# A change to a kernel

A Trainium2 kernel in raw Bass. Each change is traced through the code before it is run; then its result is given, and at the end why.

## The inputs

From the reference program:

~~~python
D_MODEL = 1024
BATCH = 1
SEQ = 512
DEPTH = 4
N_MIXERS = 3
EPS = 1e-6
N_GLA = (DEPTH + 2) // 3
N_SGU = (DEPTH + 1) // 3
N_FOX = DEPTH // 3
GLA_HEADS = 4
GLA_DK = D_MODEL // (2 * GLA_HEADS)
GLA_DV = D_MODEL // GLA_HEADS
GLA_KD = GLA_HEADS * GLA_DK
GLA_VD = GLA_HEADS * GLA_DV
GLA_RANK = 16
GLA_NORMALIZER = 16.0
GLA_CHUNK = 64
GLA_IN = 2 * GLA_KD + 2 * GLA_VD + GLA_RANK
SGU_WIDTH = D_MODEL
SGU_GROUPS = 4
SGU_GDIM = SGU_WIDTH // SGU_GROUPS
SGU_CHUNK = 128
SGU_IN = 3 * SGU_WIDTH
FOX_HEADS = 16
FOX_DH = 64
FOX_AD = FOX_HEADS * FOX_DH
FOX_BLOCK = 128
FOX_IN = 4 * FOX_AD + FOX_HEADS
FORGET_BIAS_INIT = 2.0
DEPTH_2 = 2
N_MIXERS_2 = 2
NEG_INF = -1e30
MIX_WIDTH = D_MODEL
TOK_WIDTH = 3 * MIX_WIDTH // 4
MEM_WIDTH = MIX_WIDTH // 4
DILATED_GROUPS = ((128, 1), (512, 4), (2048, 16))
ATT_HEAD_DIM = 64
ATT_HEADS = TOK_WIDTH // ATT_HEAD_DIM
HEADS_PER_GROUP = ATT_HEADS // len(DILATED_GROUPS)
BAND_BLOCK = 64
REL_BUCKETS = 32
REL_MAX_DIST = 1024
def setup_inputs(seed=0):
    out = dict(first_inputs(seed))
    for name, value in second_inputs(seed + 1).items():
        if name != "x":
            out[name + "_2"] = value
    return out
def setup_inputs(seed=0):
    import zlib
    import numpy as np
    out = dict(_drawn_inputs(seed))
    spreads = {}
    factors = {'fox_b_f': 75.176, 'dn_out_norm_2': 19.72, 'fox_g_q': 3.718, 'fox_g_k': 3.915}
    for name, (base, spread) in spreads.items():
        noise = np.random.default_rng([zlib.crc32(name.encode()), seed]).standard_normal(out[name].shape)
        drawn = base * np.exp(spread * noise) if base else spread * noise
        out[name] = jnp.asarray(drawn.astype(out[name].dtype))
    for name, factor in factors.items():
        out[name] = (out[name] * factor).astype(out[name].dtype)
    return out
~~~

## The kernel

This version passes the check below. Parts that the changes do not touch are left out, as marked.

~~~python
import itertools
from contextlib import ExitStack
import concourse.bass as bass
from concourse import mybir
F32 = mybir.dt.float32
F32R = mybir.dt.float32r
I8 = mybir.dt.int8
BF16 = mybir.dt.bfloat16
ALU = mybir.AluOpType
ACT = mybir.ActivationFunctionType
AX = mybir.AxisListType.X
P = 128
S = 512
TT = S // P
D = 1024
KT = D // P
# ... lines 17 to 24 left out
LEVELS = [1, 2, 4, 8, 16, 32, 64]
SG, SGD = 4, 256
FH, FD = 16, 64
AH, AHG = 12, 4
# ... lines 29 to 31 left out
MH, MD, ML = 4, 64, 256
NH = 6
# ... lines 34 to 41 left out
def program(nc, io, out):
    ctx = ExitStack()
    with ctx:
# ... lines 45 to 50 left out
        PS = ctx.enter_context(nc.psum_tensor("PS", [P, 8, 512], F32))
        x = sb("x", [P, TT, D])
        with nc.sbuf_tensor("hT_a", [P, KT, S], F32) as hT_a, nc.sbuf_tensor("hT_b", [P, KT, S], F32) as hT_b:
            pass
        hT_hi = sb("hT_hi", [P, KT, S], F32R)
        hT_lo = sb("hT_lo", [P, KT, S], F32R)
        with nc.sbuf_tensor("w_raw", [P, NS, CK, BW], F32) as w_raw:
# ... lines 58 to 71 left out
        with nc.sbuf_tensor("tmp_r", [P, 2, BW], F32R) as tmp_r, nc.sbuf_tensor("ajunk_r", [P, BW], F32R) as ajunk_r:
# ... lines 73 to 89 left out
        def then_dve(ins):
            own["dve"] += 1
            ins.then_inc(dve_own, 1)
            nc.vector.wait_ge(dve_own, own["dve"])
# ... lines 94 to 159 left out
        def dve_feed(upto):
            for n in range(fed.dve, min(upto + 1, len(chunks))):
                m = width(n)
                nc.vector.wait_ge(w_hidone, n + 1)
                nc.vector.tensor_tensor(w_lo[:, n % NS, :, 0:m], w_raw[:, n % NS, :, 0:m],
                                        w_hi[:, n % NS, :, 0:m].bitcast(F32), ALU.subtract).then_inc(w_lodone, 1)
# ... lines 166 to 182 left out
        def pe_block(b, forms, a_hi, a_lo, act_ready=None):
# ... lines 184 to 212 left out
        def small_dve(n, m):
# ... lines 214 to 217 left out
            nc.vector.tensor_tensor(small_lo[:, :, 0:m], small_raw[:, :, 0:m],
                                    small_hi[:, :, 0:m].bitcast(F32), ALU.subtract).then_inc(small.split, 1)
        def small_project(n, m, bank=1):
# ... lines 221 to 441 left out
                                               in1=by4(vcol("pre", KT * s)), op0=ALU.add, op1=ALU.mult).then_inc(modc_done, 1)
        operand_split = sem("operand_split")
        trans = sig("trans", "out sd sdx xn tr ev sp")
# ... lines 445 to 450 stand in the diff
        def pre_act_rows(q, xw, src, nt):
            for t in range(nt):
                nc.scalar.wait_ge(*xw(t))
# ... lines 454 to 469 left out
        def pre_dve_cols(q, a_hi, a_lo, nt):
            for k in range(KT):
                nc.vector.wait_ge(q.pre.hf, q.kb + k + 1)
                then_dve(nc.vector.tensor_copy(a_hi[:, k, :], hf[:, k % 2, 0:nt * P]))
                nc.vector.tensor_tensor(a_lo[:, k, :], hf[:, k % 2, 0:nt * P], a_hi[:, k, :].bitcast(F32),
                                        ALU.subtract).then_inc(q.pre.split, 1)
# ... lines 476 to 483 left out
        def trans_pe(cur, nxt, L):
# ... lines 485 to 492 left out
            def out_half(t, h):
                for e, (n, c) in enumerate(cur.ob.win[h]):
                    if t == 0:
                        t_.wait_ge(w_lodone, n + 1)
                        if cur.out_ready:
                            t_.wait_ge(*cur.out_ready(c))
# ... lines 499 to 508 left out
            if cur:
                early = cur.ob.body[0:4 if cur.mid else 2]
                ready, late = (z.before for z in sorted(cur.ob.half, key=lambda z: z.before.ev))
                for e, (n, h, c) in enumerate(cur.ob.body):
                    t_.wait_ge(w_lodone, n + 1)
                    if cur.out_ready:
                        t_.wait_ge(*cur.out_ready(c))
                    if e == 0:
                        t_.wait_ge(ps_evac, ready.ev)
                    if e >= len(early):
                        for t in range(TT):
# ... lines 520 to 526 stand in the diff
                        if cur.mid:
                            cur.mid()
                    if e == len(early) - 1:
                        if cur.mid:
                            if L < DEPTH:
# ... lines 532 to 539 stand in the diff
                    for h in range(2):
                        out_half(t, h)
                        if nxt and t >= 2 and h == 0:
# ... lines 543 to 545 left out
            if not cur:
# ... lines 547 to 592 left out
        def trans_act(cur, nxt, L):
            a = nc.scalar
            n0 = TT * L
            def squares(t):
                if t < TT - 1:
                    a.wait_ge(trans.out, (TT - 1) * (L - 1) + t + 1)
                else:
                    a.wait_ge(w_used, cur.ob.last + 1)
# ... lines 601 to 658 left out
        def trans_dve(cur, nxt, L):
            v = nc.vector
            n0 = TT * L
            def post(t):
                n = n0 - TT + t
                y = (nxt.xn if nxt else tail_junk)[:, t, :]
                if t == 0:
                    v.wait_ge(*cur.g_ready)
# ... lines 667 to 678 left out
            def split(t):
# ... lines 680 to 683 left out
                v.tensor_tensor(hT_lo[:, :, ts], th, hT_hi[:, :, ts].bitcast(F32), ALU.subtract).then_inc(trans.sp, 1)
# ... lines 685 to 714 left out
        def gla_layer(i, j):
# ... lines 716 to 764 left out
            def pe():
# ... lines 766 to 784 left out
                def finish():
                    pe_.wait_ge(q.szd, KT * (j + 1))
                    pe_mod(i + 1, (2, 3, 1))
# ... lines 788 to 937 left out
            def pool():
                p = nc.gpsimd
                pool_mod(i + 1, 28)
                for h, g in heads:
                    p.wait_ge(q.b_done, g + 1)
                    bt = b_(h).rearrange("p (t s) -> p t s", t=TT)
                    for l in range(NE):
# ... lines 945 to 953 left out
                        if l == 0:
                            p.tensor_tensor(e.rearrange("p (t s) -> p t s", t=TT),
                                            bt[:, :, P - 1:P].to_broadcast([P, TT, P]), bt, ALU.subtract).then_inc(q.e, 1)
# ... lines 957 to 962 left out
                        p.tensor_tensor(ev[:, :, 0, :], ref, bv[:, :, 0, :], ALU.subtract).then_inc(q.e, 1)
# ... lines 964 to 968 left out
            def dve():
# ... lines 970 to 1011 left out
                for h, g in heads:
                    def copy_level(l):
                        c = NE * g + l
                        v.wait_ge(*((q.pe_e, c + 1) if l else (q.dg, g + 1)))
                        mask = ident[:].bitcast(mybir.dt.int32) if l == 0 else lvl[:, l - 1, :]
# ... lines 1017 to 1072 left out
        def sgu_layer(i, j):
# ... lines 1074 to 1102 left out
            def pe():
# ... lines 1104 to 1116 left out
                def finish():
                    pe_mod(i + 1, (0, 1, 2))
# ... lines 1119 to 1143 left out
            def act():
                a = nc.scalar
                for n, b in enumerate(wb):
                    act_feed(ahead(b))
                    a.wait_ge(w_used, b.last + 1)
                    src = PS[:, bank_set(b):bank_set(b) + 4, :]
                    if b in (V0, V1):
                        a.activation(r.v[:, :, n * BW:(n + 1) * BW], src, ACT.Gelu_apprx_tanh).then_inc(ps_evac, 1)
                    elif b in (U0, U1):
                        f = 0 if b is U0 else 4
                        a.activation(r.usT[:, f:f + 4, :], src, ACT.Gelu_apprx_tanh).then_inc(ps_evac, 1)
                    else:
                        if b is Z1:
                            a.wait_ge(q.us, 1)
                        a.activation(r.zt[:], src, ACT.Silu).then_inc(ps_evac, 1)
                    if b is V1:
                        a.wait_ge(q.st_done, 1)
                        a.activation(r.rs[:], r.mv[:, :, 1], ACT.Sqrt).then_inc(q.lsd, 1)
            def pool():
                def mask():
# ... lines 1164 to 1236 left out
        su = sig("su", "sc ttr ex scl pt pts pv po")
        fox_s = sig("fox", "cols lz f1 F_done flat FR0 FR1 FR2 FR3 cm cmb bones")
        def norm_heads(base, n_tiles, per, bank, banks, sums, sq, tile, gain, rows_at, spread):
            nr = per * n_tiles
            W = P // per
            rr, rhi, rlo = (z[0:nr] for z in rows_at)
            def pe():
                t_ = nc.tensor
                for n in range(n_tiles):
                    t_.wait_ge(lens.sq, base.sq + n + 1)
                    t_.matmul(PS[0:nr, bank, :], sums[:, nr - per * n:2 * nr - per * n], sq(n), start=n == 0,
                              stop=n == n_tiles - 1).then_inc(lens.sum, 1)
                t_.wait_ge(lens.rows, base.rows + 1)
                for n in range(n_tiles):
                    if n >= 2:
                        t_.wait_ge(lens.nrm, base.nrm + n - 1)
                    t_.matmul(PS[:, banks[n % 2], :], spread(n), rhi, start=True, stop=False)
                    t_.matmul(PS[:, banks[n % 2], :], spread(n), rlo, start=False, stop=True).then_inc(lens.sum, 1)
            def act(src):
                for n in range(n_tiles):
                    if n >= 2:
                        nc.scalar.wait_ge(lens.sum, base.sum + n - 1)
                    nc.scalar.activation(sq(n), src(n), ACT.Square, scale=float(W) ** -0.5 if per == 2 else 1.0).then_inc(lens.sq, 1)
                nc.scalar.wait_ge(lens.sum, base.sum + n_tiles)
                nc.scalar.activation(rr, PS[0:nr, bank, :], ACT.Sqrt, bias=eps[0:nr]).then_inc(lens.root, 1)
            def dve():
                v = nc.vector
                v.wait_ge(lens.root, base.root + 1)
                then_dve(v.reciprocal(rr, rr))
                then_dve(v.tensor_copy(rhi, rr))
                v.tensor_tensor(rlo, rr, rhi.bitcast(F32), ALU.subtract).then_inc(lens.rows, 1)
                for n in range(n_tiles):
                    v.wait_ge(lens.sum, base.sum + n_tiles + n + 1)
                    v.scalar_tensor_tensor(out=tile(n), in0=tile(n), scalar=gain(n), in1=PS[:, banks[n % 2], :],
                                           op0=ALU.mult, op1=ALU.mult).then_inc(lens.nrm, 1)
            return Group(pe=pe, act=act, dve=dve)
        def fox_layer(i, j):
# ... lines 1274 to 1280 left out
            r = region(f"fox{j}", qT=([P, KT, S],), kT=([P, KT, S],), v=([P, TT, D],), szT=([P, KT, S],),
                       FR=([P, 4, S],), cm=([P, P],),
                       mask=([P, P], BF16), unit=([P, P], BF16), sums=([P, 4 * FH],), gains=([P, 8],),
# ... lines 1284 to 1289 left out
            sq = [r.szT[:, n, :] for n in range(4, 8)] + [Pb[:, 0, :], Pb[:, 1, :], PT[:, 1, :], root]
# ... lines 1291 to 1328 left out
            def pe():
# ... lines 1330 to 1370 left out
                def finish():
                    pe_mod(i + 1, (0, 1, 2))
# ... lines 1373 to 1548 left out
        def softmax_units(units, u0, s0, p0, buf):
# ... lines 1550 to 1553 left out
            def pe(gate, late=None, between=None):
# ... lines 1555 to 1559 left out
                def turn(w):
                    t_.wait_ge(*((su.scl, w.norm_n) if w.norm else (su.ex, w.u + 1)))
                    if w.u >= 2:
                        t_.wait_ge(su.pts, w.u - 1)
                    for k in range(w.n // P):
                        mm = t_.transpose(PS[:, 3 + w.u % 2, k * P:(k + 1) * P], Pb[:, w.u % 3, k * P:(k + 1) * P], ident[:])
                    mm.then_inc(su.pt, 1)
                def values(w):
                    t_.wait_ge(su.pts, w.u + 1)
                    if w.first and w.pair >= 2:
                        t_.wait_ge(su.po, w.pair - 1)
# ... lines 1571 to 1574 left out
                    mm.then_inc(su.pv, 1)
# ... lines 1576 to 1591 left out
            def act(out_view, between=None):
                a = nc.scalar
                def evac(w):
                    a.wait_ge(su.pt, w.u + 1)
                    if w.u >= 2:
                        a.wait_ge(su.pv, w.u - 1)
                    a.activation(PT[:, w.u % 2, 0:w.n], PS[:, 3 + w.u % 2, 0:w.n], ACT.Copy).then_inc(su.pts, 1)
                def take(w):
                    a.wait_ge(su.pv, w.u + 1)
                    dst, src = out_view(w, PS[:, 5 + w.pair % 2, :])
                    a.activation(dst, src, ACT.Copy).then_inc(su.po, 1)
                for u, w in enumerate(units):
                    a.wait_ge(su.ttr, w.u + 1)
                    p = Pb[:, w.u % 3, 0:w.n]
                    a.activation(p, p, ACT.Exp, scale=-1.0, bias=w.nm, accum_out=w.den).then_inc(su.ex, 1)
                    if u >= 1:
                        evac(units[u - 1])
                    if u >= 2 and units[u - 2].last:
                        take(units[u - 2])
                    if between:
                        between(u)
                evac(units[-1])
                if units[-2].last:
                    take(units[-2])
                take(units[-1])
            def dve(between=None):
                v = nc.vector
                def scale(w):
                    if not w.norm:
                        return
                    v.wait_ge(su.ex, w.u + 1)
                    then_dve(v.reciprocal(w.rd, w.den))
                    p = Pb[:, w.u % 3, 0:w.n]
                    v.tensor_scalar(p, p, w.rd, None, ALU.mult).then_inc(su.scl, 1)
                for u, w in enumerate(units):
                    v.wait_ge(su.sc, w.u + 1)
                    if w.u >= 3:
                        v.wait_ge(su.pt, w.u - 2)
                    v.tensor_tensor_reduce(out=Pb[:, w.u % 3, 0:w.n], in0=PS[:, w.u % 3, 0:w.n], in1=w.bias, scale=-1.0,
                                           scalar=-NEG, op0=ALU.add, op1=ALU.min, accum_out=w.nm).then_inc(su.ttr, 1)
                    if u >= 1:
                        scale(units[u - 1])
                    if between:
                        between(u)
                scale(units[-1])
# ... lines 1637 to 1651 left out
        def att_layer(l):
# ... lines 1653 to 1656 left out
            r = region("att", qk=([P, 12, S],), v=([P, TT, 3 * AHG * 64],), qm=([P, 2, S],), mk=([P, 2, ML],),
                       mv=([P, 2, ML],), B0=([P, AHG, 3 * P],), B1=([P, AHG, P],), B2=([P, AHG, P],), zero=([P, ML],),
                       oT=([P, KT, S],), P=([P, 3, 3 * P],), PT=([P, 2, 3 * P],), nd=([P, 2, AH, TT],), W=([P, TT, AH],), own=([P, TT],),
# ... lines 1660 to 1689 left out
            for pair in range(AH // 2):
                for t, e in itertools.product(range(TT), range(2)):
# ... lines 1692 to 1694 left out
                    if g == 0:
# ... lines 1696 to 1698 left out
                        tiles = range(lo, hi)
                    else:
                        k = ORDER[g](r.qk[rows, 6 + h // 2, :], t)
                        bias = (r.B1, r.B2)[g - 1][:, hh, :]
                        tiles = (t,)
# ... lines 1704 to 1735 left out
            def pe():
# ... lines 1737 to 1782 left out
                def natural_order():
                    for t in range(TT):
                        mm = t_.matmul(PS[:, 7, 64 * t:64 * t + 64], hf[:, 1, t * P:(t + 1) * P], r.nd[:, :, AHG:AH, :], start=True, stop=True)
                    mm.then_inc(q.rt, 1)
# ... lines 1787 to 1796 left out
                def between(u):
                    if u in FILL_AT:
                        fill(*FILL_AT[u])
                    if u == 17:
                        t_.wait_ge(*fill_taken(3))
                    if u == NU - 2:
                        t_.wait_ge(*fill_taken(5))
                    if u == NU - 1:
                        t_.wait_ge(*fill_taken(6))
                    if u == NU + 1:
                        t_.wait_ge(*fill_taken(7))
                        natural_order()
                    if u >= NU + 6 and u % 2 == 0:
                        weight_rows((u - NU - 6) // 2)
                t_.wait_ge(q.ready, 2)
                soft.pe([(ps_evac, qk2.ev), (q.toe, 16 * AH)], (ps_evac, v0.ev), between)
                t_.wait_ge(su.po, AH // 2 + 2)
                t_.wait_ge(q.wb, AH // 2)
            def act():
# ... lines 1816 to 1854 left out
                def between(u):
                    if u in TAKE_AT:
                        fill_take(TAKE_AT[u])
                    if u in FEED_AT:
                        act_feed(FEED_AT[u])
                    if u == NU + 3:
                        a.wait_ge(q.e1, 1)
                        a.activation(r.Ex, r.Ex, ACT.Exp, scale=-1.0).then_inc(q.e2, 1)
# ... lines 1863 to 1870 left out
            def dve():
# ... lines 1872 to 1881 left out
                def lowest():
                    v.wait_ge(q.rt, 1)
# ... lines 1884 to 1906 left out
                def gate(n):
                    v.wait_ge(q.wrow, n + 1)
                    v.wait_ge(su.po, n + 1)
                    v.tensor_tensor(hf[:, n % 2, :], PS[:, 7, :], r.oT[:, n, :], ALU.mult).then_inc(q.wb, 1)
                    v.wait_ge(q.wb, n + 1)
                    then_dve(v.tensor_copy(hT_hi[:, n, :], hf[:, n % 2, :]))
                    v.tensor_tensor(hT_lo[:, n, :], hf[:, n % 2, :], hT_hi[:, n, :].bitcast(F32), ALU.subtract).then_inc(q.os, 1)
                def between(u):
                    if u - 1 in FEED_AT:
                        dve_feed(FEED_AT[u - 1])
                    if u == NU + 3:
                        lowest()
                    if u == NU + 4:
                        weights()
                        v.wait_ge(w_used, qm.last + 1)
                    if u >= NU + 8 and u % 2 == 0:
                        gate((u - NU - 8) // 2)
# ... lines 1924 to 1926 left out
                for n in (6, 7):
                    v.wait_ge(su.po, n + 1)
                    then_dve(v.tensor_copy(hT_hi[:, n, :], r.oT[:, n, :]))
                    v.tensor_tensor(hT_lo[:, n, :], r.oT[:, n, :], hT_hi[:, n, :].bitcast(F32), ALU.subtract).then_inc(q.os, 1)
            return Group(q=q, load=load, pe=pe, act=act, pool=pool, dve=dve)
        ffn_s = sig("ffn", "sg hid")
        def ffn_layer(l, m):
# ... lines 1934 to 1949 left out
            def pe():
                for b in wb[1:]:
                    pe_block(b, T_forms(b), hT_hi, hT_lo)
            def act():
                a = nc.scalar
                for n, b in enumerate(wb):
                    act_feed(ahead(b))
                    a.wait_ge(w_used, b.last + 1)
                    if n:
                        a.wait_ge(ps_evac, wb[n - 1].ev)
                    dst, src = evac_pair(b, 0, 2, r.sg[:])
                    a.activation(dst, src, ACT.Silu).then_inc(q.sg, 1)
            def pool():
                pool_gain(l, io["norm_ffn_post_2"][m:m + 1])
            def dve():
                v = nc.vector
                for n, b in enumerate(wb):
                    dve_feed(ahead(b))
                    v.wait_ge(q.sg, NB * m + n + 1)
                    if m + n:
                        v.wait_ge(q.hid, NB * m + n)
                    dst, src = evac_pair(b, 2, 4, hf)
                    v.tensor_tensor(dst, evac_pair(b, 0, 2, r.sg[:])[0], src, ALU.mult).then_inc(ps_evac, 1)
                    v.wait_ge(ps_evac, b.ev)
                    hi = r.hi[:, 2 * n:2 * n + 2, :]
                    then_dve(v.tensor_copy(hi, hf[:]))
                    v.tensor_tensor(r.lo[:, 2 * n:2 * n + 2, :], hf[:], hi.bitcast(F32), ALU.subtract).then_inc(q.hid, 1)
# ... lines 1977 to 1987 left out
        def dn_layer(l):
            q = sig("dn", "conv gdve gact gcol mask prep eg D Dx nt at "
                    "vte qg ti head root ve rm free")
            UN = FH * TT + AH * TT + 2 * MH * TT
            B = Group(xm=UN, pc=UN, xe=UN, te=UN, tm=UN, ym=UN, ve=0, sd=FH * TT + 2 * MH * TT,
# ... lines 1993 to 2004 left out
            HP = NH
            NL = len(LEVELS)
            r, f_, m_, d_ = overlays(
                "dn", dict(qkvT=([P, 3 * HP, S],), szT=([P, HP, S],), oT=([P, 2, S],), low=([P, TT, 24],),
                           par=([P, 2, 12],), z=([P, TT, 12],), g=([P, TT, 12],), beta=([P, TT, 12],), nbeta=([P, TT, 12],),
                           G=([P, 2, TT, NH],), nE=([P, 2, TT, NH],), L=([P, TT, 12],), eL=([P, TT, 12],),
                           kd=([P, TT, 12],), tri=([P, 2, P],), cm=([P, 2, P],), zr=([P, P], F32R), sums=([P, 64],),
                           ss=([P, TT, NH],), rk=([P, TT, NH],), bq=([P, TT, NH],)),
                dict(xn=([P, 2, D],), raw=([P, 2, D],)),
# ... lines 2014 to 2021 stand in the diff
            q.xn = region("dnx", xn=([P, TT, D],)).xn
            mem_raw, mem_n = f_.raw[:], f_.xn[:]
            tile = lambda n: r.qkvT[:, HP * (n % 2) + n // 2, :]
            as_tile = lambda z: z.rearrange("p a m -> p (a m)")
            sq = [m_.squares[:, n, :] for n in range(4)] + [r.oT[:, n, :] for n in range(2)] + [hf[:, n, :] for n in range(2)] + \
# ... lines 2027 to 2032 left out
            wb = [add_block(w, [(0, 5 * BW, BW)], halves=True)] + project(w, [BW * c for c in range(5)]) + \
                 [add_block(w, [(0, 3096, 256)])]
            kv = add_block(io["mem_w_kv_2"][1], [(0, 0, BW)])
# ... lines 2036 to 2042 stand in the diff
            mem = softmax_units(mu, FH * TT + AH * TT + MH * TT, FH * TT + MH * TT, 8, Group(P=m_.P, PT=m_.PT, st=None))
            def load():
                small_load(3, g_small, 24)
                for n in range(wb[0].first, ob.first + NS):
                    sp_chunk(n)
                nc.sync.wait_ge(q.grows, 2)
                nc.sync.dma_start(gather[:, :], rows48).then_inc(q.gflat, 16)
                nc.sync.wait_ge(q.gflat, 32)
                for n in range(NH):
# ... lines 2052 to 2061 left out
            def mixed(a, lv, c, n=1):
# ... lines 2063 to 2065 left out
                return bass.AP(at.tensor, at.offset, [list(at.ap[0])] + chunk + [[2 * s, P // (2 * s)], [S + s, 2], [1, s]])
            def nth(h, lv, g):
                return 2 * ((NL - 1) * h + lv - 1) + g + 1
            def moved(h, lv, g):
                return 2 * (NL - 2) * h + 2 * (lv - 1) + g + 1
# ... lines 2071 to 2077 stand in the diff
                TTh, Tm, NT = d_.TT[:, h % 2], Tms[h % 2], NTs[h % 2]
                if hop < 2:
                    if lv == 1:
                        t_.wait_ge(q.pc, joined(h, 0))
                    else:
                        t_.wait_ge(q.pm, B.pm + moved(h, lv - 1, g))
                    for c in (2 * g, 2 * g + 1):
                        mm = t_.matmul(PS[:, g, P * (c % 2):P * (c % 2) + P], NT[:, cs(c)], mixed(Tm, lv, c), start=True, stop=True)
                    mm.then_inc(q.xm, 1)
                else:
                    t_.wait_ge(q.xe, B.xe + nth(h, lv, g))
                    Xg = lambda c: X[:, g, P * (c % 2):P * (c % 2) + P]
                    if lv < NL - 1:
                        Lg = lambda c: Lm[:, g, P * (c % 2):P * (c % 2) + P]
                        for c in (2 * g, 2 * g + 1):
                            mm = t_.matmul(PS[:, 2 + g, P * (c % 2):P * (c % 2) + P], Lg(c), Xg(c), start=True, stop=True)
                    else:
                        t_.wait_ge(q.pc, joined(h, lv - 1, g))
# ... lines 2096 to 2101 left out
            def products_pe(n, m):
                t_ = nc.tensor
                if m == 0 and n >= 3:
                    t_.wait_ge(q.free, n - 2)
                for c in range(TT):
                    mm = t_.matmul(PS[:, (7, 4)[m], cs(c)], r.qkvT[:, HP + n, cs(c)], r.qkvT[:, (HP + n, n)[m], cs(c)], start=True, stop=True)
                mm.then_inc(q.prep, 1)
# ... lines 2109 to 2115 left out
            def turn_pe(k):
                t_ = nc.tensor
                t_.wait_ge(q.root, 4 * k + 4)
                if k < NH - 2:
                    t_.wait_ge(q.te, B.te + k + 3)
                for c in range(TT):
                    mm = t_.transpose(PS[:, 7, cs(c)], d_.sq[:, cs(c)], ident[:])
                mm.then_inc(q.head, 1)
# ... lines 2124 to 2129 left out
            def recur_pe(h, c, hop):
                t_ = nc.tensor
                for d in range(2):
# ... lines 2133 to 2135 left out
                    if hop == 0:
# ... lines 2137 to 2142 left out
                        if c:
                            t_.wait_ge(q.sd, B.sd + j + 1)
                            t_.matmul(PS[:, 4 + d, 0:P], r.qkvT[:, HP + h, cc], d_.S[:, d, :], start=True, stop=True).then_inc(q.rm, 1)
                            qg = r.qkvT[:, h, cc] if d == 0 else d_.qg[:, h % 2, cc]
                            t_.matmul(PS[:, 6, cc], qg, d_.S[:, d, :], start=False, stop=False)
                    elif hop == 1:
                        if c:
                            t_.wait_ge(q.rr, B.rr + j + 1)
                        elif d == 0:
                            t_.wait_ge(q.pc, joined(h, NL - 1, 1))
                            t_.wait_ge(q.at, 2 * h + 2)
                            t_.wait_ge(q.kte, B.kte + h + 1)
                        rhs = d_.r[:, d, :] if c else d_.v[:, h % 2, cc]
                        t_.matmul(PS[:, 4 + d, P:2 * P], d_.TT[:, h % 2, 1 - d, cc], rhs, start=True, stop=True).then_inc(q.vm, 1)
                    else:
                        t_.wait_ge(q.ve, B.ve + i + 1)
                        if c < TT - 1:
                            kd = r.qkvT[:, 2 * HP + h, cc] if d == 0 else d_.ks[:, h % 2, cc]
                            t_.matmul(PS[:, 4 + d, 2 * P:3 * P], kd, d_.vn[:, d, :], start=True, stop=True).then_inc(q.sm, 1)
# ... lines 2162 to 2164 left out
            def pe():
# ... lines 2166 to 2183 left out
                t_.wait_ge(q.mask, 1)
                t_.wait_ge(lens.sq, L0 + 2 * NH)
                for n in range(2 * NH):
                    z, m = 32 * (n % 4), n // 4
                    t_.matmul(PS[z:z + 32, 3, :], r.sums[:, 32 - m:64 - m], sq[n], start=m == 0, stop=m == 2).then_inc(lens.sum, 1)
# ... lines 2189 to 2201 left out
                for c in range(TT):
                    mm = t_.transpose(PS[:, 2, cs(c)], sq[0][:, cs(c)], ident[:])
# ... lines 2204 to 2206 left out
                t_.wait_ge(q.gdve, 3)
                t_.wait_ge(q.mask, 4)
                for d in range(2):
                    t_.matmul(PS[:, 7, 24 * d:24 * d + 24], r.tri[:, d, :], r.g[:, :, NH * d:NH * d + NH], start=True, stop=True)
# ... lines 2211 to 2221 stand in the diff
                for h in range(NH + 1):
                    n = h + 1
                    for lv in range(1, NL):
                        for hop in range(4):
                            if h < NH:
# ... lines 2227 to 2229 left out
                            if h >= 2 and lv == 1 and hop == 1:
                                turn_pe(h - 2)
                            if n < NH:
                                if lv == 4 and hop == 2:
                                    products_pe(n, 0)
                                if lv == 5 and hop == 1:
                                    products_pe(n, 1)
                                    rows_pe(n, 0)
                                if lv == 6 and hop == 1:
# ... lines 2239 to 2247 stand in the diff
                a = nc.scalar
                for n, b in zip(kinds, wb):
                    if n == 6:
                        a.wait_ge(lens.sum, 2 * L0 + 2 * NH)
                        a.activation(sq[0], PS[:, 3, :], ACT.Copy).then_inc(lens.rows, 1)
# ... lines 2253 to 2271 left out
                    if n == 2:
                        a.wait_ge(ps_evac, b.ev)
                        a.wait_ge(mem_x.split, 2 * KT)
                        for m in range(2 * NH):
                            a.activation(sq[m], tile(m), ACT.Square).then_inc(lens.sq, 1)
                a.wait_ge(q.gdve, 2)
# ... lines 2278 to 2288 left out
                a.wait_ge(q.gdve, 4)
                a.activation(r.ss[:], r.ss[:], ACT.Sqrt)
                a.wait_ge(q.gdve, 5)
                a.activation(r.eL[:], r.L[:], ACT.Exp)
                a.activation(r.nE[:], r.G[:], ACT.Exp)
# ... lines 2294 to 2301 stand in the diff
                    if n:
# ... lines 2303 to 2308 stand in the diff
                        ins = a.activation(d_.v[:, n % 2, cs(c)], PS[:, 5, cs(c)], ACT.Identity, scale=r.ss[:, c, n:n + 1])
                    ins.then_inc(q.vte, 1)
                def upright_act(n):
                    a.wait_ge(q.tm, B.tm + n + 1)
                    a.wait_ge(q.at, 2 * n + 1)
                    a.activation(Ms[n % 2], PS[:, 7, :], ACT.Copy).then_inc(q.te, 1)
                def keys_act(n):
                    a.wait_ge(q.prep, 4 * n + 4)
                    for d in range(2):
                        kd = (r.qkvT[:, 2 * HP + n, :], d_.ks[:, n % 2, :])[d]
                        for c in range(TT):
                            ins = a.activation(kd[:, cs(c)], PS[:, 5, cs(c)], ACT.Identity,
                                               scale=r.kd[:, c, NH * d + n:NH * d + n + 1])
                    ins.then_inc(q.kte, 1)
                def recur_act(k, step):
                    for d in range(2):
                        c = step if d == 0 else TT - 1 - step
# ... lines 2326 to 2333 stand in the diff
                for h in range(NH + 1):
                    n = h + 1
                    for lv in range(1, NL):
                        if h < NH:
                            for g in range(2):
                                if lv < NL - 1:
                                    a.wait_ge(q.pc, joined(h, lv - 1, g))
                                    a.activation(Lm[:, g, :], mixed(d_.TT[:, h % 2], lv, 2 * g, 2), ACT.Copy)
                                a.wait_ge(q.xm, B.xm + nth(h, lv, g))
# ... lines 2343 to 2353 left out
                        if h and lv == 5:
                            a.wait_ge(q.root, 4 * h - 2)
                            a.activation(d_.rt[:], d_.rt[:], ACT.Sqrt).then_inc(q.root, 1)
                        if h and lv == TT:
                            a.wait_ge(q.head, 2 * h - 1)
                            if h > 1:
                                a.wait_ge(q.os, B.os + h - 1)
# ... lines 2361 to 2364 left out
            def pool():
# ... lines 2366 to 2374 left out
                p.memset(m_.mst[:], 0.0).then_inc(q.mask, 1)
# ... lines 2376 to 2378 left out
                ins.then_inc(q.mask, 1)
                for d, sgn in ((0, 1), (1, -1)):
# ... lines 2381 to 2384 left out
                    p.affine_select(out=r.cm[:, d, :], in_=r.cm[:, d, :], compare_op=ALU.is_ge, fill=NEG, base=0,
                                    pattern=[[sgn, P]], channel_multiplier=-sgn).then_inc(q.mask, 1)
                p.wait_ge(su.po, 10)
                for n in range(NH):
                    if n >= 2:
                        p.wait_ge(q.xm, B.xm + nth(n - 2, NL - 1, 1))
# ... lines 2391 to 2401 left out
                    p.tensor_tensor(d_.qg[:, n % 2, :], d_.eb[:], r.qkvT[:, n, :], ALU.mult).then_inc(q.qg, 1)
# ... lines 2403 to 2405 left out
            def dve():
# ... lines 2407 to 2409 left out
                for n, b in zip(kinds, wb):
# ... lines 2411 to 2421 left out
                    tiles = 4 if n < 4 else 2
                    for tap in (2, 0, 1, 3, 4):
                        o = tap - CONV // 2
                        lo, hi = max(0, -o), S - max(0, o)
                        for j in range(tiles):
# ... lines 2427 to 2432 left out
                            else:
                                v.wait_ge(q.conv, step - tiles + 1)
# ... lines 2435 to 2442 left out
                for d in range(2):
                    v.tensor_tensor(r.z[:, :, NH * d:NH * d + NH], r.low[:, :, 12 * d:12 * d + NH],
                                    r.par[:, 1:2, NH * d:NH * d + NH].to_broadcast([P, TT, NH]), ALU.add).then_inc(q.gdve, 1)
# ... lines 2446 to 2448 left out
                v.scalar_tensor_tensor(out=r.g[:], in0=r.g[:], scalar=-1.0, in1=r.par[:, 0:1, :].to_broadcast([P, TT, 12]),
                                       op0=ALU.mult, op1=ALU.mult).then_inc(q.gdve, 1)
# ... lines 2451 to 2457 left out
                for d in range(2):
                    ins = v.tensor_tensor(r.beta[:, :, NH * d:NH * d + NH], r.beta[:, :, NH * d:NH * d + NH], r.rk[:], ALU.mult)
                then_dve(ins)
                v.tensor_scalar(r.nbeta[:], r.beta[:], -1.0, None, ALU.mult).then_inc(q.gdve, 1)
                v.wait_ge(q.gcol, 1)
                v.tensor_copy(r.G[:].rearrange("p d t h -> p (d t h)"), PS[:, 7, 0:48])
                then_dve(v.tensor_copy(r.L[:].rearrange("p t h -> p (t h)"), PS[:, 7, 48:96]))
                for d in range(2):
                    ins = v.tensor_tensor(r.kd[:, :, NH * d:NH * d + NH], r.L[:, :, NH * d:NH * d + NH], r.G[:, d, :, :], ALU.subtract)
# ... lines 2467 to 2474 stand in the diff
                    for c in range(TT):
                        ins = v.scalar_tensor_tensor(out=decay(n, d)[:, cs(c)], in0=gr(n, d)[:, cs(c)],
                                                     scalar=r.G[:, d, c, n:n + 1], in1=r.cm[:, d, :],
                                                     op0=ALU.subtract, op1=ALU.add)
                    ins.then_inc(q.D, 1)
                def weigh_dve(n, d):
                    W = NTs[n % 2]
                    v.wait_ge(q.Dx, 2 * n + d + 1)
                    for c in range(TT):
                        if d == 0:
                            ins = v.tensor_scalar(W[:, cs(c)], decay(n, 0)[:, cs(c)], r.nbeta[:, c, n:n + 1], None, ALU.mult)
                        else:
                            ins = v.scalar_tensor_tensor(out=W[:, cs(c)], in0=decay(n, 1)[:, cs(c)],
                                                         scalar=r.nbeta[:, c, NH + n:NH + n + 1], in1=W[:, cs(c)],
                                                         op0=ALU.mult, op1=ALU.add)
                    then_dve(ins)
# ... lines 2491 to 2496 stand in the diff
                        v.tensor_tensor(d_.AT[:, n % 2, d, :], decay(n, d), PS[:, 4, :], ALU.mult).then_inc(q.at, 1)
                def neighbours_dve(n, side):
                    mask = lvl[:, 0, :].rearrange("p (b h) -> p b h", h=2).unsqueeze(1).to_broadcast([P, TT, P // 2, 2])
                    if side == 0:
                        v.wait_ge(q.ti, 2 * n + 2)
                        v.wait_ge(q.nt, n + 1)
                        into, off = d_.TT[:, n % 2], NTs[n % 2]
                    else:
                        v.wait_ge(q.te, B.te + n + 1)
                        into, off = Tms[n % 2], Ms[n % 2]
                    for e in range(2):
                        rows = into[:, e, :].rearrange("p (c b h) -> p c b h", c=TT, h=2)[:, :, :, e]
                        ins = v.copy_predicated(rows, mask[:, :, :, e], off.rearrange("p (c b h) -> p c b h", c=TT, h=2)[:, :, :, e])
                    if side:
                        ins.then_inc(q.pc, 1)
                def level_dve(h, lv):
                    s = LEVELS[lv]
                    mask = lvl[:, lv, :].rearrange("p (b h s) -> p b h s", h=2, s=s).unsqueeze(1).to_broadcast([P, 2, P // (2 * s), 2, s])
                    for g in range(2):
                        v.wait_ge(q.ym, B.ym + nth(h, lv, g))
                        new = [PS[:, 2 + g, m:m + 256].rearrange("p (c b h s) -> p c b h s", c=2, h=2, s=s) for m in (0, 256)]
                        if lv < NL - 1:
                            v.copy_predicated(mixed(Tms[h % 2], lv, 2 * g, 2), mask, new[0]).then_inc(q.pm, 1)
                        v.copy_predicated(mixed(d_.TT[:, h % 2], lv, 2 * g, 2), mask, new[1]).then_inc(q.pc, 1)
                def residual_dve(k, step):
                    for d in range(2):
                        c = step if d == 0 else TT - 1 - step
                        v.wait_ge(q.rm, B.rm + ((TT - 1) * k + step - 1) * 2 + d + 1)
                        v.scalar_tensor_tensor(out=d_.r[:, d, :], in0=PS[:, 4 + d, 0:P], scalar=r.nE[:, d, c, k:k + 1],
                                               in1=d_.v[:, k % 2, cs(c)], op0=ALU.mult, op1=ALU.add).then_inc(q.rr, 1)
                def state_dve(k, step):
                    for d in range(2):
                        c = step if d == 0 else TT - 1 - step
                        j = ((TT - 1) * k + step) * 2 + d
                        v.wait_ge(q.sm, B.sm + j + 1)
                        new = PS[:, 4 + d, 2 * P:3 * P]
                        if step == 0:
                            v.tensor_copy(d_.S[:, d, :], new).then_inc(q.sd, 1)
                        else:
                            v.wait_ge(q.sd, B.sd + j - 1)
# ... lines 2537 to 2539 left out
                def gate_dve(k, part):
                    gated = r.szT[:, k, :]
                    if part == 0:
                        v.wait_ge(q.root, 4 * k + 1)
                        v.tensor_tensor(d_.rt[:], d_.rt[:], r.bq[:, :, k], ALU.add).then_inc(q.root, 1)
                    elif part == 1:
                        v.wait_ge(q.root, 4 * k + 3)
                        then_dve(v.reciprocal(d_.rt[:], d_.rt[:]))
                        by_chunk = lambda a: a.rearrange("p (c s) -> p c s", c=TT)
                        v.tensor_tensor(by_chunk(d_.sq[:]), by_chunk(PS[:, 6, :]), d_.rt[:].unsqueeze(2).to_broadcast([P, TT, P]),
# ... lines 2550 to 2552 left out
                        v.scalar_tensor_tensor(out=gated, in0=PS[:, 7, :], scalar=conv_cols[:, NCONV - 1:NCONV],
                                               in1=gated, op0=ALU.mult, op1=ALU.mult).then_inc(q.free, 1)
                    else:
# ... lines 2556 to 2567 stand in the diff
                for h in range(NH + 1):
                    n, k = h + 1, h - 1
                    for lv in range(1, NL):
# ... lines 2571 to 2574 left out
                        if n < NH:
                            if lv == 2 or lv == 3:
                                decay_dve(n, lv - 2)
                            if lv == 4 or lv == 5:
                                weigh_dve(n, lv - 4)
                            if lv == 5:
# ... lines 2581 to 2604 stand in the diff
                 lambda: dn_layer(6), lambda: ffn_layer(7, 1)]
        layers = []
        for n, layer in enumerate(LAYER):
# ... lines 2608 to 2685 left out
~~~

## The check

Each version is built for the chip and then run in the instruction-level simulator with its race detector on. The run must end, and the outputs must be finite and agree with the reference within bounds. A version can fail by a data race, a semaphore race, a deadlock, NaN or inf, wrong values, a read of memory that it has not written, or a refusal by the build. The simulator fills memory that was never written with NaN and refuses most reads of bytes that still belong to an earlier tile.

## Change 1, to the kernel above

~~~diff
--- before.py
+++ after.py
@@ -445,6 +445,7 @@
         def norm_front(q, m):
             sides.n, sides.last = 0, [None, None]
             q.i, q.st, q.mid, q.mod_bank = m, stat, None, 2 if m in (0, 3) else 0
+            q.tiles, q.rest = ((2, 3), (0, 1)), None
             q.region_free = (trans.tr, TT * (m + 1))
         def wide(k):
             return PS[:, k, 0:2 * P]
@@ -520,7 +521,7 @@
                             mm = out_pass(n, h, c, t)
                         mm.then_inc(w_used, 1)
                     else:
-                        for t in (2, 3):
+                        for t in cur.tiles[0]:
                             out_pass(n, h, c, t)
                     if e == 1:
                         t_.wait_ge(ps_evac, late.ev)
@@ -532,8 +533,10 @@
                                 pe_mod_turn(L, cur.mod_bank)
                                 t_.wait_ge(modc_done, L + 1)
                             t_.wait_ge(*cur.g_ready)
+                        if cur.rest:
+                            t_.wait_ge(*cur.rest)
                         for n, h, c in early:
-                            for t in (0, 1):
+                            for t in cur.tiles[1]:
                                 mm = out_pass(n, h, c, t)
                             mm.then_inc(w_used, 1)
                 for t in range(TT):
@@ -2014,8 +2017,8 @@
                 dict(hi=([P, KT, ML], F32R), lo=([P, KT, ML], F32R), qm=([P, 2, S],), mk=([P, 2, ML],), mv=([P, 2, ML],), zero=([P, ML],), P=([P, 3, ML],),
                      PT=([P, 2, ML],), mst=([P, 4, 4],), squares=([P, 4, S],)),
                 dict(v=([P, 2, S],), TT=([P, 2, 2, S],), AT=([P, 2, 2, S],), qg=([P, 2, S],), ks=([P, 2, S],),
-                     W=([P, S],), eb=([P, S],), S=([P, 2, P],), r=([P, 2, P],), vn=([P, 2, P],), sq=([P, S],), rt=([P, TT],)))
-            NTs, Ms = (d_.W[:], hT_a[:, 5, :]), (hT_b[:, 4, :], hT_b[:, 5, :])
+                     W=([P, S],), S=([P, 2, P],), r=([P, 2, P],), vn=([P, 2, P],), eb=([P, S],), sq=([P, S],), rt=([P, TT],)))
+            NTs, Ms = (hT_a[:, 5, :], d_.W[:]), (hT_b[:, 4, :], hT_b[:, 5, :])
             Tms = (hT_a[:, 6:8, :], hf)
             X, Lm = hT_b[:, 6:8, 0:2 * P], hT_b[:, 6:8, 2 * P:4 * P]
             decay = lambda n, d: hT_a[:, 4, :] if d else Ms[n % 2]
@@ -2036,7 +2039,8 @@
             ob = add_out(io["dn_w_out_2"][0])
             q.ins, q.ob, q.halves, q.tok = wb, ob, True, None
             q.modulated, q.scale, q.bias = None, vcol("mix_pre", KT), None
-            q.a_hi, q.a_lo, q.out_ready = hT_hi, hT_lo, None
+            q.a_hi, q.a_lo, q.out_ready = hT_hi, hT_lo, lambda c: (q.os, B.os + (2, 4, KT, KT)[c])
+            q.tiles, q.rest = ((0, 1), (2, 3)), (q.os, B.os + KT)
             q.grow, q.g_ready = grow.row, (grow.landed, 16 * (l - DEPTH + 1))
             g_small = w.rearrange("(k p) n -> p k n", p=P)[:, :, 3072:3096]
             mu = memory_units(m_)
@@ -2071,7 +2075,9 @@
             def left(h, lv, g):
                 return 2 * (NL - 2) * h + 2 * (lv - 1) + g + 1
             def joined(h, lv, g=0):
-                return B.pc + (2 * NL - 1) * h + (2 * lv + g if lv else 1)
+                if lv == 0:
+                    return B.pc + (2 * NL - 1) * h + (-1 if h else 1)
+                return B.pc + (2 * NL - 1) * h + 2 * lv + g + (lv == NL - 1 and h < NH - 1)
             def invert_pe(h, lv, hop):
                 t_ = nc.tensor
                 g = hop % 2
@@ -2211,11 +2217,13 @@
                 t_.matmul(PS[:, 7, 48:96], ones[:], r.g[:], start=True, stop=True).then_inc(q.gcol, 1)
                 t_.wait_ge(q.gdve, 5)
                 t_.transpose(PS[0:48, 7, P:2 * P], r.G[:].rearrange("p d t h -> p (d t h)"), ident[:]).then_inc(q.gturn, 1)
-                mem.pe([(q.mask, 4), (q.gdve, 4)])
+                def between(u):
+                    if u == 4:
+                        t_.wait_ge(q.grows, 2)
+                        products_pe(0, 0)
+                mem.pe([(q.mask, 4), (q.gdve, 4)], None, between)
                 t_.wait_ge(su.po, 10)
-                t_.wait_ge(q.grows, 2)
-                for m in range(2):
-                    products_pe(0, m)
+                products_pe(0, 1)
                 rows_pe(0, 0)
                 upright_pe(0)
                 rows_pe(0, 1)
@@ -2239,9 +2247,9 @@
                                     rows_pe(n, 1)
                         if n < NH and lv == 5:
                             upright_pe(n)
-                    if h == NH:
-                        turn_pe(h - 1)
-                t_.wait_ge(q.os, B.os + KT)
+                def finish():
+                    turn_pe(NH - 1)
+                q.mid = finish
             def conv_done(n):
                 return 20 * (n + 1) if n < 4 else 90
             def act():
@@ -2294,8 +2302,6 @@
                 a.activation(r.kd[:], r.kd[:], ACT.Exp).then_inc(q.gact, 1)
                 a.wait_ge(q.gturn, 2)
                 a.activation(rows48, PS[0:48, 7, P:2 * P], ACT.Copy).then_inc(q.grows, 1)
-                mem.act(lambda w, src: (r.oT[:, w.local_pair, :], src))
-                a.wait_ge(su.po, 10)
                 def decay_act(n, d):
                     a.wait_ge(q.gr[n % 2], landed(n))
                     a.wait_ge(q.D, 2 * n + d + 1)
@@ -2303,6 +2309,8 @@
                         a.wait_ge(q.qg, 2 * n)
                     a.activation(d_.eb[:] if d else ajunk[:], gr(n, d), ACT.Exp).then_inc(q.eg, 1)
                     a.activation(decay(n, d), decay(n, d), ACT.Exp).then_inc(q.Dx, 1)
+                mem.act(lambda w, src: (r.oT[:, w.local_pair, :], src), lambda u: decay_act(0, u - 12) if u in (12, 13) else None)
+                a.wait_ge(su.po, 10)
                 def values_act(n):
                     a.wait_ge(q.prep, 4 * n + 3)
                     for c in range(TT):
@@ -2326,8 +2334,6 @@
                         a.wait_ge(q.vm, B.vm + (TT * k + step) * 2 + d + 1)
                         a.activation(d_.vn[:, d, :], PS[:, 4 + d, P:2 * P], ACT.Identity,
                                      scale=r.beta[:, c, NH * d + k:NH * d + k + 1]).then_inc(q.ve, 1)
-                for d in range(2):
-                    decay_act(0, d)
                 values_act(0)
                 upright_act(0)
                 keys_act(0)
@@ -2467,8 +2473,6 @@
                 ins.then_inc(q.gdve, 1)
                 v.wait_ge(q.gact, 2)
                 v.tensor_scalar(r.nE[:], r.nE[:], -1.0, None, ALU.mult).then_inc(q.gdve, 1)
-                mem.dve()
-                v.wait_ge(su.po, 10)
                 v.wait_ge(q.gdve, 6)
                 def decay_dve(n, d):
                     v.wait_ge(q.gr[n % 2], landed(n))
@@ -2491,6 +2495,15 @@
                 def keys_dve(n):
                     v.wait_ge(q.prep, 4 * n + 1)
                     v.tensor_tensor(NTs[n % 2], NTs[n % 2], PS[:, 7, :], ALU.mult).then_inc(q.nt, 1)
+                def between(u):
+                    if u in (10, 11):
+                        decay_dve(0, u - 10)
+                    if u in (13, 14):
+                        weigh_dve(0, u - 13)
+                    if u == 14:
+                        keys_dve(0)
+                mem.dve(between)
+                v.wait_ge(su.po, 10)
                 def queries_dve(n):
                     v.wait_ge(q.prep, 4 * n + 2)
                     for d in range(2):
@@ -2556,12 +2569,8 @@
                         v.wait_ge(q.free, k + 1)
                         then_dve(v.tensor_copy(hT_hi[:, k, :], gated))
                         v.tensor_tensor(hT_lo[:, k, :], gated, hT_hi[:, k, :].bitcast(F32), ALU.subtract).then_inc(q.os, 1)
-                        v.wait_ge(q.os, B.os + k + 1)
-                for d in range(2):
-                    decay_dve(0, d)
-                for d in range(2):
-                    weigh_dve(0, d)
-                keys_dve(0)
+                        if k < NH - 1:
+                            v.wait_ge(q.os, B.os + k + 1)
                 queries_dve(0)
                 for side in range(2):
                     neighbours_dve(0, side)
@@ -2581,24 +2590,23 @@
                                 keys_dve(n)
                             if lv == 6:
                                 neighbours_dve(n, 0)
+                                neighbours_dve(n, 1)
                         if h < NH:
                             level_dve(h, lv)
                         if h and lv < TT:
                             state_dve(k, lv - 1)
+                        if h == NH and 3 <= lv <= TT:
+                            then_dve(v.tensor_copy(hT_hi[:, 3 + lv, :], r.oT[:, lv - 3, :]))
+                            v.tensor_tensor(hT_lo[:, 3 + lv, :], r.oT[:, lv - 3, :], hT_hi[:, 3 + lv, :].bitcast(F32),
+                                            ALU.subtract).then_inc(q.os, 1)
                         if h and lv == 5:
                             gate_dve(k, 0)
-                        if n < NH:
-                            if lv == 5:
-                                queries_dve(n)
-                            if lv == 6:
-                                neighbours_dve(n, 1)
+                        if n < NH and lv == 5:
+                            queries_dve(n)
                         if h and lv == 6:
                             gate_dve(k, 1)
                 for part in (2, 3):
                     gate_dve(NH - 1, part)
-                for n in range(2):
-                    then_dve(v.tensor_copy(hT_hi[:, 6 + n, :], r.oT[:, n, :]))
-                    v.tensor_tensor(hT_lo[:, 6 + n, :], r.oT[:, n, :], hT_hi[:, 6 + n, :].bitcast(F32), ALU.subtract).then_inc(q.os, 1)
             return Group(q=q, load=load, pe=pe, act=act, pool=pool, dve=dve)
         LAYER = [lambda: gla_layer(0, 0), lambda: sgu_layer(1, 0), lambda: fox_layer(2, 0),
                  lambda: gla_layer(3, 1), lambda: att_layer(4), lambda: ffn_layer(5, 0),
~~~

### Trace

1. Hunks in order.
- norm_front: defaults `q.tiles = ((2, 3), (0, 1))`, `q.rest = None`.
- trans_pe: the first early pass uses `cur.tiles[0]`; the second uses `cur.tiles[1]`, after an optional `cur.rest` wait.
- dn overlay: `eb` moves behind `vn`; the two entries of `NTs` (hT_a row 5, `d_.W`) swap.
- dn out: `out_ready` on q.os with (2, 4, 8, 8); tiles (0, 1) first; `rest` = os 8.
- `joined`: new q.pc numbers.
- PE: `products_pe(0, 0)` (bank 7, q.prep) moves into softmax unit 4.
- PE tail: `turn_pe(5)` becomes `q.mid`; the os wait is dropped.
- ACT: `decay_act(0, ·)` moves into units 12 and 13.
- DVE: decay, weigh and keys for head 0 move into units 10 to 14.
- DVE: `neighbours_dve(n, 1)` moves ahead of level 6; the oT splits move to h=6, lv=3 and 4; the os wait for k=5 goes.

2. Defaults. (2,3) then (0,1) reproduces the old loops, so other layers are unchanged where norm_front supplies the fields. The dn call to norm_front is left out; `q.mid` and `q.st` come from the same place.

3. Overlay bytes, with consecutive placement. m_: hi 0–8 KiB, lo 8–16, qm 16–20, mk 20–22, mv 22–24, zero 24–25, P 25–28, PT 28–30, mst 64 B at 30, squares from 30 KiB+64 to 38 KiB+64. d_: v 0–4, TT 4–12, AT 12–20, qg 20–24, ks 24–28, W 28–30, S 30–31, r 31–32, vn 32–33, eb 33–35, sq 35–37. Does the early write of `d_.eb` hit live softmax data? The old eb at 30–32 would have hit mst; the new one lies in squares 1 and 2. PE read those in the sums matmuls, and ACT has passed `a.wait_ge(lens.sum, 2 * L0 + 2 * NH)`. No live softmax byte is touched. W lies on PT, but with the swap only head 1 writes it first, at h=0, after the softmax; head 0 uses hT_a row 5.

4. hT rows during the softmax. hT_a and hT_b are released before hT_hi and hT_lo are allocated, so they should share addresses. Early decay writes hT_b 4 and hT_a 4; weigh writes hT_a 5. The projections reading hT_hi and hT_lo precede mem.pe on PE, whose matmuls complete in program order according to the Trainium skill's TensorE page, and DVE has passed `su.sc` for unit 10. `r.cm` comes from Pool; PE's gate on `(q.mask, 4)` precedes those scores, so DVE is ordered behind it.

5. Can the interleaving deadlock? There are 16 units. DVE 10 and 11 give D=1, 2 after `q.gr` lands; that DMA needs grows 2, given by ACT before mem.act. ACT at u=12 needs ttr of 12, then pt of 11, which needs scale(11), issued in DVE u=12. Then decay_act gives Dx 1. DVE 13 waits Dx 1: available. ACT 13 needs ttr of 13 and scale(12), both issued before DVE's between(13) blocks. DVE 14 waits Dx 2: available. `keys_dve(0)` waits prep 1, given at PE unit 4. The chain advances.

6. Bank 7 at PE unit 4. Its last reader is ACT's rows48 copy, covered by `t_.wait_ge(q.grows, 2)`. Softmax uses banks 0–2, 3–4 and 5–6. `products_pe(0, 1)` writes bank 4 and stays after su.po 10. The prep order 1, 2 is kept.

7. q.pc by hand, NL=7, 13 per head, relative to B.pc. neighbours(0,1) makes 1. h=0 lv 1–5 make 2..11. At lv 6 neighbours(1,1) makes 12, then level 6 makes 13 and 14. joined(0,5,1)=11, joined(0,6,0)=12+1=13, joined(0,6,1)=14, joined(1,0)=13−1=12, joined(1,1,0)=15. Middle: joined(3,0)=38; after h=2's lv 5 the count is 26+11=37, and the neighbour makes 38. Last: h=5 level 6 has no neighbour, so joined(5,6,·)=77, 78 = 6·13. All agree.

8. The weaker joined(h,0) no longer implies level 6 of h−1. What relied on that? Lm: ACT at h, lv 1 overwrites it; PE's last read was lv 5 of h−1, and 13h−1 follows level 5, which waited ym. Banks 0/1: PE at lv 6 hop 2 waited xe. Banks 2/3: invert_pe(h,1,2) writes bank 2 while level_dve(h−1,6) may still read it. The xe wait does not cover that.

9. Follow that question. recur_pe with hop 1, c=0 contains `t_.wait_ge(q.pc, joined(h, NL - 1, 1))` for head h−1. The call is in lines 2227–2229, left out. DVE's state_dve(k, lv−1) in the same lv and the hop argument place recur hop 1 of step 0 at lv 1 hop 1, before invert hop 2. On that reading PE waits for 13h+1 before touching bank 2.

10. neighbours_dve(n,1) before level 6 waits te of n. upright_pe(n) is issued at PE lv 5, and queries_dve(n) at DVE lv 5 gives `at` 2n+1. ACT's printed waits at lv 6 need xm, which comes from PE and level 5, not level 6. Tms[n%2] belongs to the other parity from head h. No cycle shows.

11. Output. os order: gates 0–3 (4), gate 4 (5), oT splits (7), gate 5 (8). Parts 2 and 3 of gate 4 belong to lines 2571–2574, above the splits. c=0 needs rows 0, 1 (os 2); c=1 needs os 4; the rest 8. At h=6 the splits write hT_hi 6, 7 (Tms[0], last used by head 4) and hT_lo 6, 7 (X, Lm); DVE has passed ym for head 5 level 6. oT was covered by su.po 10.

12. Does trans_pe stall before `mid`? Only e=0 and e=1 run before it, then `turn_pe(5)`. If body starts with low c, these need at most os 4, met before. They also need w_lodone for two out chunks; sync loads up to `ob.first + NS`, while the feeding lines are left out. Gate 5 can then finish, os reaches 8, and `cur.rest` releases. The added g_ready wait is one DVE already needed.

13. Out banks. Other layers run pe_mod over banks (2,3,1) or (0,1,2) while tiles 2, 3 accumulate, so tiles 2, 3 must sit in 4–7 and tiles 0, 1 in 0–3. Inversion leaves 0–3 after pc 78, which recur of head 5 waited. Gate 5 reads 6 and 7; tiles 2, 3 start after os 8, which follows both reads.

14. Weighing. No certain fault appears. The riskiest new access is bank 2/3 at lv 1, closed by the recur wait on joined(h, 6, 1) as placed in step 9; next is the out-chunk feed before `mid`, a possible deadlock. The forecast is a pass.

Verdict before the run: it passes the check (chance of passing: 77 in 100).

### Result

The version failed with a data race.

~~~text
PsumBankConflict: PSUM bank conflict (core 0): PE WRITE(PS) and the earlier DVE READ(PS) both use PSUM bank 2, partitions 0-31, and nothing orders them: the earlier instruction is DVE instruction #1915 and engine PE is only synchronized with DVE instructions through #1914.
Prior Instruction I-22163 : DVE CopyPredicated wait:S[su_pv]>=155 out=[dt.float32@dn_TT_set:[[2048, 128], [128, 2], [576, 2], [1, 64]]] in=[dt.int8@lvl_set+768:[[1792, 128], [0, 2], [1, 128]], dt.float32@PS_set+1280:[[4096, 128], [1, 256]]]  update:S[su_ttr]++1
Current Instruction I-15411 :  PE Matmult wait:S[su_ex]>=157 out=[dt.float32@PS_set+1024:[[4096, 128], [1, 128]]] in=[dt.float32@hT_b_set+3072:[[4096, 128], [1, 128]], dt.float32@hT_b_set+3328:[[4096, 128], [1, 128]]] start_tensor_calc=True stop_tensor_calc=True tile_size=(128, 128) tile_position=(0, 0) 
~~~

## Trying a fix

Step 8 named this: `su_ex` >= 157 fits `invert_pe(1, 1, 2)`, `su_pv` >= 155 fits `level_dve(0, 6)`. DVE #1914 is likely the moved neighbour, #1915 the level 6 read. The run refutes step 9's recur placement, so `invert_pe` is given its own wait, for each `g`.

~~~diff
--- before.py
+++ after.py
@@ -2093,4 +2093,6 @@
                 else:
                     t_.wait_ge(q.xe, B.xe + nth(h, lv, g))
+                    if h and lv == 1:
+                        t_.wait_ge(q.pc, joined(h - 1, NL - 1, g))
                     Xg = lambda c: X[:, g, P * (c % 2):P * (c % 2) + P]
                     if lv < NL - 1:
~~~

The wait asks for 13h+g relative to `B.pc`, the last `level_dve(h - 1, 6)` read of bank 2+g, so both banks are closed. DVE needs only matmuls issued for head h-1 to get there, so no cycle appears. Banks 0 and 1, `X` and `Lm` stay ordered through `xm` and `xe`. The remaining risk is a fault hidden later, mainly the out-chunk feed before `q.mid` and the early output passes. Chance of passing: 80 in 100.

The patched version passed the check.

The run confirms that the wait orders both banks and brings no deadlock in the simulator; the patched version was not run on a chip. It cures the fault. For head 1, PE gives up starting hop 2 of level 1 before head 0's level-6 copy for `g` = 0; hops 0 and 1 keep the looser count. For heads 2 to 5 the new wait appears redundant. There `turn_pe(h - 2)` runs at level 1, hop 1, and waits for `q.root` at `4 * (h - 2) + 4`. That count should come from `gate_dve(h - 2, 1)`, which DVE issues after `level_dve(h - 1, 6)`; the line with its increment is left out. The forecast's "DVE needs only matmuls issued for head h-1" is false: `neighbours_dve(n, 1)` comes first there and waits for `B.te + n + 1`, with `n` = h.

## Why change 1 failed

The rule comes from the message and the Trainium skill's PSUM page: a TensorE write and a VectorE access in one bank and quadrant must be ordered. Before the change, `neighbours_dve(n, 1)` came after `level_dve`, so the level-1 wait on `joined(h, 0)` covered both level-6 reads. On a chip, overlap raises `PSUM_COLLISION` and corrupts the read. Whether the timing overlaps is not run.

The trace in hindsight. Step 8 found the place: "The xe wait does not cover that." Step 9 then closed it by assuming that the `recur_pe` call precedes `invert_pe(h, 1, 2)`. No printed line gives that order, and step 14 repeated the assumption and forecast a pass on it.

The printed code showed the gap. Inside `invert_pe`, the only waits before the bank 2 write are `joined(h, 0)`, which step 7 itself computed as 12 for head 1, and `q.xe`. Step 7 also put the level-6 copies at 13 and 14. By those waits alone the read was unordered. For head 1, the head in the message, the printed `turn_pe` call does not run, so only a call in the lines left out could have ordered it; the old `joined(1, 0)` = 14 showed what had protected it.

The counts of step 7 hold on recount, as do the bytes of step 3. The deadlock considered in steps 12 and 14 did not occur in the patched version, which shares those lines.

To carry over. When a producer moves earlier on its queue and its semaphore count drops, list every access that the old, larger count also covered, PSUM reads included. Each needs another ordering, direct or through a chain of waits, before the next access that conflicts with it. Where that ordering rests on the place of a call that is not printed, it is an assumption and not a proof.
